# A change to a kernel

A Trainium2 kernel in raw Bass. Each change is traced through the code before it is run; then its result is given, and at the end why.

## The inputs

From the reference program:

~~~python
D_MODEL = 2048
BATCH = 1
SEQ = 256
DEPTH = 2
CHUNK = 64
N_MIXERS = 2
N_A = (DEPTH + N_MIXERS - 1) // N_MIXERS
N_B = DEPTH // N_MIXERS
NORM_EPS = 1e-6
SGU_BLOCK = 128
SGU_WIDTH = 2 * D_MODEL
SGU_GROUPS = 16
SGU_GROUP_DIM = SGU_WIDTH // SGU_GROUPS
MLA_HEADS = 16
Q_LORA_RANK = 448
KV_LORA_RANK = 512
QK_NOPE_DIM = 128
QK_ROPE_DIM = 64
V_HEAD_DIM = 128
MLA_WIDTH = MLA_HEADS * V_HEAD_DIM
ROPE_THETA = 10000.0
Q_BLOCK = 128
DEPTH_2 = 1
HG_HEADS = 8
HG_KDIM = 128
HG_VDIM = 128
HG_QF = HG_HEADS * HG_KDIM
HG_WIDTH = HG_HEADS * HG_VDIM
HG_CHUNK = 64
AT_HEADS = 16
AT_KV_HEADS = 2
AT_HEAD_DIM = 64
AT_GROUP = AT_HEADS // AT_KV_HEADS
AT_WIDTH = AT_HEADS * AT_HEAD_DIM
AT_KV_WIDTH = AT_KV_HEADS * AT_HEAD_DIM
WINDOW = 128
BLOCK = 128
D_FF = 4 * D_MODEL
EPS = 1e-6
SPLIT_SIZES = (HG_QF, HG_QF, HG_WIDTH, HG_WIDTH, AT_WIDTH, AT_KV_WIDTH, AT_KV_WIDTH, D_MODEL, D_MODEL)
D_IN = sum(SPLIT_SIZES)
_drawn_inputs = setup_inputs
def setup_inputs(seed=0):
    out = dict(first_inputs(seed))
    for name, value in second_inputs(seed + 1).items():
        if name != "x":
            out[name + "_2"] = value
    return out
def setup_inputs(seed=0):
    import zlib
    import numpy as np
    out = dict(_drawn_inputs(seed))
    spreads = {}
    factors = {'ada_b': 2.765,
     'sgu_norm_g': 5.411,
     'sgu_b_s': 4.506,
     'mla_q_norm_g': 7.779,
     'mla_kv_norm_g': 3.465,
     'q_norm_2': 3.831,
     'k_norm_2': 5.216,
     'sinks_2': 27.317}
    for name, (base, spread) in spreads.items():
        noise = np.random.default_rng([zlib.crc32(name.encode()), seed]).standard_normal(out[name].shape)
        drawn = base * np.exp(spread * noise) if base else spread * noise
        out[name] = __import__('jax').numpy.asarray(drawn.astype(out[name].dtype))
    for name, factor in factors.items():
        out[name] = (out[name] * factor).astype(out[name].dtype)
    return out
~~~

## The kernel

This version passes the check below. Parts that the changes do not touch are left out, as marked.

~~~python
from contextlib import ExitStack, contextmanager
import concourse.bass as bass
import numpy as np
from concourse import mybir
ALU = mybir.AluOpType
ACT = mybir.ActivationFunctionType
F32 = mybir.dt.float32
F32R = mybir.dt.float32r
BF16 = mybir.dt.bfloat16
U32 = mybir.dt.uint32
AX = mybir.AxisListType.X
P = 128
T = 2
S = 256
D = 2048
KT = D // P
W2 = 4096
NB = 512
EPS = 1e-6
RAWS = 4
CHUNKS = 4
CW = 1024
AHEAD = 3
LAND = 80
# ... lines 25 to 27 left out
C_ID, C_TRI, C_ROPE, C_MASK, C_DIST, C_SLOPE, C_END = 0, 128, 256, 512, 896, 1280, 1296
A_C, A_PRE, A_POST, A_MIX, A_FFN, A_KVG, A_ROWS = 0, 16, 48, 80, 96, 112, 116
# ... lines 30 to 50 left out
    def __init__(self, base=0):
        self.base, self.each, self.turn = base, 0, None
    def at(self, more=0):
        v = self.base + more
        return v if self.turn is None else self.turn * self.each + v
# ... lines 56 to 58 left out
        self.raw, self.chunk, self.acc, self.stg, self.tg, self.ada, self.nrm, self.dv, self.ac, self.po, self.head, self.swa, self.hg, self.sq, self.kept, self.bsq, self.sums = self.by.values()
# ... lines 60 to 69 left out
        c.turn, c.base = None, start[k] + n_turns * c.each
ADA_HEAD = 8
# ... lines 72 to 106 left out
def build(nc, d, out):
    ctx = ExitStack()
    with ctx:
        def sb(name, shape, dt=F32):
            return ctx.enter_context(nc.sbuf_tensor(name, shape, dt))
        def sem(name):
            return ctx.enter_context(nc.semaphore(name))
        cst = sb("cst", [P, C_END])
        va, vb = sb("va", [P, A_ROWS]), sb("vb", [P, B_ROWS])
        mod = sb("mod", [P, 2, 48])
        cond = sb("cond", [P, KT])
        hscale = sb("hscale", [P, KT])
# ... lines 119 to 121 left out
        ss, var, sd, rstd = (sb(k, [P, T]) for k in ("ss", "var", "sd", "rstd"))
        bss = sb("bss", [P, T, 4])
        xss = sb("xss", [P, T, 4])
        early = sb("early", [P, 1])
        cnt = sb("cnt", [P, T, 8, 6])
        agg, nmr = sb("agg", [P, 2 * T]), sb("nmr", [P, T])
        tick = sb("tick", [P, RAWS + 1])
        a_hi = ctx.enter_context(nc.sbuf_tensor("a_hi", [P, KT, S], F32R, align_bytes=2 * CW))
        a_lo = ctx.enter_context(nc.sbuf_tensor("a_lo", [P, KT, S], F32R, align_bytes=2 * CW))
# ... lines 131 to 135 left out
        raw = sb("raw", [P, RAWS, 2 * CW])
        stage = sb("stage", [P, T, NB])
        tf = sb("tf", [P, 2, NB])
        acc, acc_s, acc_b = sb("acc", [P, NB]), sb("acc_s", [P, NB]), sb("acc_b", [P, NB])
        with nc.sbuf_tensor("ws", [P, 16, P], F32) as ws, nc.sbuf_tensor("wt", [P, 16, P], F32) as wt, \
                nc.sbuf_tensor("gain", [P, W2], F32) as gain:
            xt = gain[:, :].rearrange("p (k s) -> p k s", k=KT)
        with ExitStack() as over:
            def ov(name, shape):
                return over.enter_context(nc.sbuf_tensor(name, shape, F32))
# ... lines 146 to 158 left out
            nrm = ov("nrm", [P, 3, T, 18])
            w_nm, w_sum, w_es, w_rec = (ov(k, [P, T]) for k in ("w_nm", "w_sum", "w_es", "w_rec"))
            h_n = ov("h_n", [P, 3, T])
        b_hi = ctx.enter_context(nc.sbuf_tensor("b_hi", [P, KT, S], F32R, align_bytes=2 * CW))
        b_lo = ctx.enter_context(nc.sbuf_tensor("b_lo", [P, KT, S], F32R, align_bytes=2 * CW))
# ... lines 164 to 178 left out
        m_t2 = tf[:, 0, 0:S]
        ident = cst[:, C_ID:C_ID + P]
        tri = cst[:, C_TRI:C_TRI + P]
        ps = ctx.enter_context(nc.psum_tensor("ps", [P, 8, NB], F32))
        landed = [sem(f"raw_landed{k}") for k in range(RAWS)]
        raw_free, hi_ready, lo_ready, chunk_used = (sem(k) for k in ("raw_free", "hi_ready", "lo_ready", "chunk_used"))
        acc_free, stage_free = sem("acc_free"), sem("stage_free")
        small_landed, x_landed, gain_landed, rows_landed = (sem(k) for k in ("small_landed", "x_landed", "gain_landed", "rows_landed"))
        set_up = sem("set_up")
        vec_turned, vec_kept, cond_ready = sem("vec_turned"), sem("vec_kept"), sem("cond_ready")
        ada_acc, ada_summed, ada_kept = sem("ada_acc"), sem("ada_summed"), sem("ada_kept")
        t_turned, t_kept, t_hi, t_lo = (sem(k) for k in ("t_turned", "t_kept", "t_hi", "t_lo"))
        n_ss, n_var, n_sd, n_rstd, n_out = (sem(k) for k in ("n_ss", "n_var", "n_sd", "n_rstd", "n_out"))
        v_ready, ln_done, sp_turned, sp_kept, sp_mixed, vm_act, vm_vec = (sem(k) for k in ("v_ready", "ln_done", "sp_turned", "sp_kept", "sp_mixed", "vm_act", "vm_vec"))
        gain_cols, gate_rows, x_updated = sem("gain_cols"), sem("gate_rows"), sem("x_updated")
        dv_step, po_step = sem("dv_step"), sem("po_step")
        c_ready, kr_kept = sem("c_ready"), sem("kr_kept")
        m_qn_kept, m_kn_kept, m_v_kept, m_roped, m_scored, m_maxed, m_exped, m_turned, m_ptk, m_pv, m_rcp, m_out = (
            sem(k) for k in ("m_qn_kept", "m_kn_kept", "m_v_kept", "m_roped", "m_scored", "m_maxed", "m_exped", "m_turned", "m_ptk", "m_pv", "m_rcp", "m_out"))
        y_ready = sem("y_ready")
        q_cur, w_scored, w_maxed, w_exped, w_turned, w_ptk, w_pv, w_rcp, w_out = (
            sem(k) for k in ("q_cur", "w_scored", "w_maxed", "w_exped", "w_turned", "w_ptk", "w_pv", "w_rcp", "w_out"))
        h_in, h_fg, h_log, h_turned, h_cumk, h_diff, h_exp, h_prod, h_amm, h_am, h_ktk, h_upd, h_st, h_om, h_sq, h_v1, h_sd1, h_done = (
            sem(f"h_{k}") for k in ("in", "fg", "log", "turned", "cumk", "diff", "exp", "prod", "amm", "am", "ktk", "upd", "st", "om", "sq", "v1", "sd1", "done"))
        q_ss, q_sd, q_normed, q_turned, q_kept = (sem(k) for k in ("q_ss", "q_sd", "q_normed", "q_turned", "q_kept"))
        stored, ws_landed, ln_scaled = sem("stored"), sem("ws_landed"), sem("ln_scaled")
        vu_done = sem("vu_done")
        block_sq, gate_kept, y_gated = sem("block_sq"), sem("gate_kept"), sem("y_gated")
        half_done, x_done = sem("half_done"), sem("x_done")
# ... lines 208 to 220 stand in the diff
        def whole(kts=4, width=NB):
            return lambda s: s[:, 0:kts * width].rearrange("p (k n) -> p k n", k=kts)
        def sp_block(sp, n, w, col, k0=0, slabs=4, ada=None, half=0):
            for g in range(slabs):
                load(sp, n, (whole(), kslab(w, k0 + g, col), LAND))
                if ada is not None and g % 2:
                    load(sp, n, (whole(), kslab(ada[0], 2 * half + g // 2, ada[1]), LAND))
        def sp_pairs(sp, n, w, col, n_turns, k0=0, slabs=4, ada=None):
            per = 8 * slabs // 4 + (4 if ada is not None else 0)
            with turns(sp, n, n_turns, raw=per) as i:
                for b in range(2):
                    a = None if ada is None else (ada[0], i * NB + ada[1])
                    sp_block(sp, n, w, i * (2 * NB) + (col + b * NB), k0, slabs, a, b)
        @block.sync
        def _(sp):
            n = Counts()
            sp.wait_ge(set_up, 2)
            sp.dma_start(cst[:, :], d["constants"]).then_inc(small_landed, 16)
            ra, rb = tf[:, 0, 0:P], tf[:, 0, P:2 * P]
# ... lines 240 to 250 left out
            for place, source in small:
                sp.dma_start(place, source).then_inc(small_landed, 16)
# ... lines 253 to 283 left out
            def head_parts(kind, i, e):
# ... lines 285 to 289 left out
                if kind == "z":
                    k0, col = i % 8 * 2, 1024 + i // 8 * NB
                    return [(lambda s: s[:, e * CW:(e + 1) * CW].rearrange("p (k n) -> p k n", k=2), wk[:, k0:k0 + 2, col:col + NB])]
                col, k0 = i // 2 * 1024, i % 2 * 2
# ... lines 294 to 327 left out
            for b in range(3):
                sp.wait_ge(stage_free, 2 + STAGED - 8 + 2 * (b + 1))
                sp.dma_start(o[:, :, b * NB:(b + 1) * NB], x[:, :, b * NB:(b + 1) * NB]).then_inc(stored, 16)
            for t, at in ((0, slice(D - NB, D)), (1, slice(D - NB, D - NB // 2))):
                sp.wait_ge(x_done, t + 1)
                sp.dma_start(o[:, t, at], x[:, t, at]).then_inc(stored, 16)
            sp.wait_ge(stored, 6 * 16)
        def hi_next(act, n, ahead=AHEAD):
# ... lines 336 to 340 left out
            act.wait_ge(landed[r % RAWS], here)
            act.wait_ge(chunk_used, n.chunk.at(ahead + 1))
            nc.scalar.activation(hi[:, q % CHUNKS, :], raw[:, r % RAWS, q % 2 * CW:(q % 2 + 1) * CW],
                                 ACT.Copy).then_inc(hi_ready, 1)
# ... lines 345 to 349 left out
        def act_result(act, n, dst, func=ACT.Copy, aset=None, width=NB, normed=False):
            act.wait_ge(chunk_used, n.chunk.at(CHUNKS))
            if normed:
                act.wait_ge(n_rstd, n.nrm.base)
            for t in range(T):
# ... lines 355 to 358 left out
                nc.scalar.activation(to, ps[:, 2 * s + t, 0:width], func, scale=rstd[:, t:t + 1] if normed else 1.0).then_inc(acc_free, 1)
# ... lines 360 to 362 left out
        def mla_out(act, h):
            act.wait_ge(m_pv, 1 + h + 1)
            act.wait_ge(m_rcp, h + 1)
            for t in range(T):
                nc.scalar.activation(v[:, t, D + h * P:D + (h + 1) * P], ps[:, 5, t * P:(t + 1) * P], ACT.Copy,
                                     scale=m_rec[:, t:t + 1]).then_inc(m_out, 1)
# ... lines 369 to 416 left out
        def act_squares(act, n, src, ready=None):
            for t in range(T):
                if ready is not None:
                    act.wait_ge(x_updated, ready + t + 1)
                one = src(t)
                if n.sq.base or t:
                    act.wait_ge(n_ss, n.sq.base + t)
                nc.scalar.activation(junk[:, 0:one.shape[-1]], one, ACT.Square, accum_out=ss[:, t:t + 1]).then_inc(n_ss, 1)
            n.sq.base += 2
        def act_root(act, n):
            act.wait_ge(n_var, n.nrm.base + 1)
            if n.nrm.base:
                act.wait_ge(n_rstd, n.nrm.base)
            nc.scalar.activation(sd[:, :], var[:, :], ACT.Sqrt).then_inc(n_sd, 1)
            n.nrm.base += 1
        def act_split(act, n, groups, dst, w=P, scale=None, modulated=False, fresh=False, bank=4):
            for g in range(groups):
                if modulated:
                    n.kept.base += 1
                    act.wait_ge(t_kept, n.kept.base)
                    source = tf[0:w, n.tg.base % 2, :]
                else:
                    act.wait_ge(t_turned, n.tg.base + 1)
                    source = ps[0:w, bank + n.tg.base % 2, :]
                if g == 0 and not fresh:
                    act.wait_ge(chunk_used, n.chunk.base + CHUNKS)
                if scale is None:
                    ins = nc.scalar.activation(dst[0:w, 2 * g:2 * g + 2, :], source.rearrange("p (k s) -> p k s", k=2), ACT.Copy)
                else:
                    for e in range(2):
                        ins = nc.scalar.activation(dst[0:w, 2 * g + e, :], source[:, e * S:(e + 1) * S], ACT.Copy, scale=scale(2 * g + e))
                ins.then_inc(t_hi, 1)
                n.tg.base += 1
        def act_tile_root(act, n, t):
            act.wait_ge(n_var, n.nrm.base + 1)
            act.wait_ge(n_rstd, n.nrm.base)
            nc.scalar.activation(sd[:, t:t + 1], var[:, t:t + 1], ACT.Sqrt).then_inc(n_sd, 1)
            n.nrm.base += 1
# ... lines 455 to 464 left out
        def act_pair(act, n, i, t, p, layer):
            act.wait_ge(t_turned, n.tg.base + 1)
            to = slice(t * P, (t + 1) * P)
            for e in range(2):
                k, bank = 2 * p + e, ps[:, 4 + i % 4, e * P:(e + 1) * P]
                if layer is None:
                    ins = nc.scalar.activation(a_hi[:, k, to], bank, ACT.Copy, scale=va[:, A_MIX + k:A_MIX + k + 1])
                else:
                    if i >= 4 and e == 0:
                        act.wait_ge(t_lo, n.tg.base - 3)
                    ins = nc.scalar.activation(turned_x[:, i % 4, e, :], bank, ACT.Identity,
                                               bias=mod[:, layer, k:k + 1], scale=hscale[:, k:k + 1])
            if layer is not None:
                ins.then_inc(t_kept, 1)
                n.kept.base += 1
                act.wait_ge(t_kept, n.kept.base)
                ins = nc.scalar.activation(a_hi[:, 2 * p:2 * p + 2, to], turned_x[:, i % 4, :, :], ACT.Copy)
            ins.then_inc(t_hi, 1)
            n.tg.base += 1
        @block.scalar
        def _(act):
# ... lines 486 to 512 stand in the diff
                    act.wait_ge(centred, 1)
                for t in range(T):
                    piece = v[:, t, g * NB:(g + 1) * NB]
                    nc.scalar.activation(piece, piece, ACT.Identity, bias=nmr[:, t:t + 1], scale=rstd[:, t:t + 1]).then_inc(ln_scaled, 1)
            def gelu(j):
                for t in range(T):
                    act.wait_ge(stage_free, 2 + PARTIAL - 2 * PHASE_W + 2 * j + t + 1)
                    place = v[:, t, j * NB:(j + 1) * NB] if j < 8 else y[:, t, (j - 8) * NB:(j - 7) * NB]
                    nc.scalar.activation(place, place, ACT.Gelu).then_inc(rounded, 1)
            hi_next(act, n, 0)
            modulated(0)
            for k in range(1, AHEAD):
                hi_next(act, n, k)
            for p in range(PHASES):
                for j in range(PHASE_W):
# ... lines 528 to 530 left out
                    if p < 3 and j == 9:
                        modulated(p + 1)
# ... lines 533 to 596 left out
            act.wait_ge(scales, 5)
# ... lines 598 to 626 left out
            def keys_kept():
                act.wait_ge(chunk_used, n.chunk.base + 1 + CHUNKS)
                for e in range(2):
                    nc.scalar.activation(m_kn[:, e * NB:(e + 1) * NB], ps[:, e, :], ACT.Copy).then_inc(m_kn_kept, 1)
            def values_kept(g):
                act.wait_ge(m_pv, 1 + 4 * g)
                for t in range(T):
                    nc.scalar.activation(m_v[:, t, :], ps[:, t, :], ACT.Copy).then_inc(m_v_kept, 1)
            def query_kept():
                nc.scalar.activation(m_qn, ps[:, 4, 0:S], ACT.Copy).then_inc(m_qn_kept, 1)
# ... lines 637 to 730 left out
            def head_roots(k):
                h0, h1 = QK_HEADS[k]
                act.wait_ge(q_ss, k + 1)
                nc.scalar.activation(nrm[:, 1, :, h0:h1], nrm[:, 0, :, h0:h1], ACT.Sqrt).then_inc(q_sd, 1)
# ... lines 735 to 741 left out
            def mixed_turn(half, i, first=False, last=False):
                for e in range(2):
# ... lines 744 to 754 left out
                    for t in range(T):
                        nc.scalar.activation(y[:, t, bass.ds(i * P + (1024 + half * 512 + e * 64), 64)],
                                             ps[:, 6, t * 64:(t + 1) * 64], ACT.Copy, scale=w_rec[:, t:t + 1]).then_inc(w_out, 1)
# ... lines 758 to 765 left out
                nc.scalar.activation(h_v[:, :, :], part(2), ACT.Copy).then_inc(acc_free, 2)
# ... lines 767 to 771 left out
                nc.scalar.activation(h_cum[:, :], ps[:, 5, 0:S], ACT.Copy).then_inc(h_cumk, 1)
                act.wait_ge(h_diff, n.hg.at(1))
                nc.scalar.activation(h_e[:, 0, :], h_d[:, 0, :], ACT.Exp).then_inc(h_exp, 1)
                nc.scalar.activation(h_e[:, 1, :], h_d[:, 0, :], ACT.Exp, scale=-1.0).then_inc(h_exp, 1)
                nc.scalar.activation(h_e[:, 2, :], h_cum[:, :], ACT.Exp).then_inc(h_exp, 1)
                nc.scalar.activation(h_e[:, 3, :], h_d[:, 1, :], ACT.Exp, scale=-1.0).then_inc(h_exp, 1)
                act_steps(act, n, 3)
                act.wait_ge(h_amm, n.hg.at(1))
                nc.scalar.activation(h_kt[:, :, :], ps[:, 7, 0:S].rearrange("p (t c) -> p t c", t=T), ACT.Copy).then_inc(h_ktk, 1)
# ... lines 781 to 803 left out
            gained = lambda g: act_split(act, n, 1, b_hi[:, 2 * g:2 * g + 2, :], fresh=True,
                                         scale=lambda k: va[:, A_FFN + 2 * g + k:A_FFN + 2 * g + k + 1])
# ... lines 806 to 867 left out
        def raw_done(dve, n):
            k = n.raw.base % RAWS
            nc.vector.memset(tick[:, k:k + 1], 0.0).then_inc(raw_free, 1)
            n.raw.base += 1
# ... lines 872 to 875 left out
        def ada_sum(dve, n, a, out=acc, chains=(ps[:, 6, :], acc_b[:, :])):
            k = n.raw.base % RAWS
            here = LAND * (n.raw.base // RAWS + 1)
            if n.raw.turn is not None:
                here = n.raw.turn * (LAND // RAWS * n.raw.each) + here
            dve.wait_ge(landed[k], here)
            for j in range(4):
                w, c = raw[:, k, j * NB:(j + 1) * NB], cond[:, 4 * a + j:4 * a + j + 1]
                to = chains[j % 2]
                if a or j >= 2:
                    dve.wait_ge(dv_step, n.dv.at(-1))
                    ins = nc.vector.scalar_tensor_tensor(out=out[:, :] if a == j == 3 else to, in0=w, scalar=c, in1=to, op0=ALU.mult, op1=ALU.add)
                else:
                    if n.sums.base:
                        dve.wait_ge(ada_acc, n.sums.at())
                    ins = nc.vector.tensor_scalar(to, w, c, None, ALU.mult)
                ins.then_inc(dv_step, 1)
                n.dv.base += 1
            if a == 3:
                dve.wait_ge(dv_step, n.dv.at())
                nc.vector.tensor_tensor(out[:, :], chains[0], out[:, :], ALU.add).then_inc(ada_acc, 1)
# ... lines 897 to 903 stand in the diff
            for s in range(k):
                if not last or s < k - AHEAD:
                    lo_next(dve, n)
                if ada and n.chunk.base % 4 == 0:
                    ada_sum(dve, n, n.chunk.base // 4 % 4)
                n.chunk.base += 1
        def dve_root(dve, n, width):
            nc.vector.tensor_scalar(var[:, :], ss[:, :], 1.0 / width, EPS, ALU.mult, ALU.add).then_inc(n_var, 1)
            dve.wait_ge(n_sd, n.nrm.base + 1)
            nc.vector.reciprocal(rstd[:, :], sd[:, :]).then_inc(n_rstd, 1)
            n.nrm.base += 1
            dve.wait_ge(n_rstd, n.nrm.base)
# ... lines 916 to 924 left out
        def dve_split(dve, n, groups, hi_to, lo_to, w=P, scale=None, bank0=4):
            for g in range(groups):
# ... lines 927 to 929 left out
                if scale is None:
                    ins = nc.vector.tensor_tensor(lo_to[0:w, k:k + 2, :], bank.rearrange("p (k s) -> p k s", k=2),
                                                  hi_to[0:w, k:k + 2, :].bitcast(F32), ALU.subtract)
                else:
                    for e in range(2):
                        ins = nc.vector.scalar_tensor_tensor(out=lo_to[0:w, k + e, :], in0=bank[:, e * S:(e + 1) * S], scalar=scale(k + e),
                                                             in1=hi_to[0:w, k + e, :].bitcast(F32), op0=ALU.mult, op1=ALU.subtract)
                ins.then_inc(t_lo, 1)
                n.tg.base += 1
        def dve_split_modulated(dve, n, groups, hi_to, lo_to, scale, shift):
            def rest(g):
                dve.wait_ge(t_hi, g + 1)
                k = 2 * (g - first)
                nc.vector.tensor_tensor(lo_to[:, k:k + 2, :], tf[:, g % 2, :].rearrange("p (k s) -> p k s", k=2),
                                        hi_to[:, k:k + 2, :].bitcast(F32), ALU.subtract).then_inc(t_lo, 1)
            first = n.tg.base
            for g in range(first, first + groups):
                dve.wait_ge(t_turned, g + 1)
                if g >= 2:
                    dve.wait_ge(t_lo, g - 1)
# ... lines 950 to 953 left out
                ins.then_inc(t_kept, 1)
# ... lines 955 to 969 left out
        def norm_x(dve, n):
            dve_norm(dve, n, D)
            for t in range(T):
                nc.vector.tensor_scalar(y[:, t, :], x[:, t, :], rstd[:, t:t + 1], None, ALU.mult).then_inc(n_out, 1)
        def dve_blocks_turning(dve, n, hi_to, lo_to, ada=None):
# ... lines 975 to 997 left out
        def dve_tile_rstd(dve, n, t):
            dve.wait_ge(n_sd, n.nrm.base + 1)
            nc.vector.reciprocal(rstd[:, t:t + 1], sd[:, t:t + 1]).then_inc(n_rstd, 1)
            n.nrm.base += 1
            dve.wait_ge(n_rstd, n.nrm.base)
# ... lines 1003 to 1005 left out
        def dve_x_update(dve, t, b):
            at = slice(b * NB, (b + 1) * NB)
            nc.vector.scalar_tensor_tensor(out=x[:, t, at], in0=y[:, t, at], scalar=rstd[:, t:t + 1], in1=x[:, t, at],
                                           op0=ALU.mult, op1=ALU.add).then_inc(x_updated, 1)
        def dve_x_normal(dve, t, b):
            at = slice(b * NB, (b + 1) * NB)
            nc.vector.tensor_scalar(y[:, t, at], x[:, t, at], rstd[:, t:t + 1], None, ALU.mult).then_inc(n_out, 1)
        def dve_pair(dve, n, i, t, p, layer):
            dve.wait_ge(t_hi, n.tg.base + 1)
            to = slice(t * P, (t + 1) * P)
            if layer is None:
                for e in range(2):
                    k = 2 * p + e
                    ins = nc.vector.scalar_tensor_tensor(out=a_lo[:, k, to], in0=ps[:, 4 + i % 4, e * P:(e + 1) * P],
                                                         scalar=va[:, A_MIX + k:A_MIX + k + 1], in1=a_hi[:, k, to].bitcast(F32),
                                                         op0=ALU.mult, op1=ALU.subtract)
            else:
                ks = slice(2 * p, 2 * p + 2)
                ins = nc.vector.tensor_tensor(a_lo[:, ks, to], turned_x[:, i % 4, :, :], a_hi[:, ks, to].bitcast(F32), ALU.subtract)
            ins.then_inc(t_lo, 1)
            n.tg.base += 1
        def keep_gate(dve, layer):
            dve.wait_ge(gate_rows, layer + 1)
            nc.vector.tensor_copy(grow, ps[:, 4:8, :].rearrange("p a b -> p (a b)")).then_inc(gate_kept, 1)
        def gate_cols(dve, n, layer):
            nc.vector.tensor_tensor(gpost[:, :], mod[:, layer, 32:48], va[:, A_POST + 16 * layer:A_POST + 16 * layer + 16],
                                    ALU.mult).then_inc(gain_cols, 1)
        @block.vector
        def _(dve):
            n = Counts()
# ... lines 1036 to 1057 stand in the diff
                nc.vector.tensor_tensor(mod[:, 0, k4], mod[:, 0, k4], vb[:, B_ADA + 4 * p:B_ADA + 4 * p + 4], ALU.add)
                then(dve, n, nc.vector.tensor_tensor(mod[:, 0, c4], mod[:, 0, c4], vb[:, B_ADA + 16 + 4 * p:B_ADA + 20 + 4 * p], ALU.add))
                nc.vector.scalar_tensor_tensor(out=hscale[:, k4], in0=mod[:, 0, c4], scalar=1.0,
                                               in1=va[:, A_PRE + 4 * p:A_PRE + 4 * p + 4], op0=ALU.add, op1=ALU.mult).then_inc(scales, 1)
            def split(p):
                n.kept.base += 2
                for g in range(2 * p, 2 * p + 2):
                    dve.wait_ge(t_hi, g + 1)
                    nc.vector.tensor_tensor(a_lo[:, 2 * g:2 * g + 2, :], tf[:, g % 2, :].rearrange("p (k s) -> p k s", k=2),
                                            a_hi[:, 2 * g:2 * g + 2, :].bitcast(F32), ALU.subtract).then_inc(t_lo, 1)
                    n.tg.base += 1
            def stats(j):
                for t in range(T):
                    dve.wait_ge(rounded, 2 * j + t + 1)
                    nc.vector.bn_stats(cnt[:, t, j, :], v[:, t, j * NB:(j + 1) * NB]).then_inc(v_ready, 1)
            def phase_sum(m):
# ... lines 1074 to 1082 stand in the diff
            lo_next(dve, n, 2)
            for p in range(PHASES):
                for j in range(PHASE_W):
                    lo_next(dve, n)
                    n.chunk.base += 1
                    phase_sum(p * PHASE_W + j + 1)
                    lo_next(dve, n)
                    n.chunk.base += 1
                    n.acc.base += 2
                    if j in (5, 8):
                        ada_keep(dve, n, 0, (4 * p + 4 if p < 3 else 32) + ((16 if p < 3 else 4) if j == 8 else 0))
                    if p == 1 and 1 <= j < 5:
# ... lines 1095 to 1098 left out
                    if p < 3 and j == 8:
                        modulated(p + 1)
# ... lines 1101 to 1110 left out
                    if p == 3 and j == 10:
                        dve.wait_ge(n_sd, n.nrm.base + 1)
                        nc.vector.reciprocal(rstd[:, :], sd[:, :]).then_inc(n_rstd, 1)
                        n.nrm.base += 1
                        dve.wait_ge(n_rstd, n.nrm.base)
                        nc.vector.scalar_tensor_tensor(out=nmr[:, :], in0=agg[:, :].rearrange("p (t k) -> p t k", k=2)[:, :, 0], scalar=-1.0,
                                                       in1=rstd[:, :], op0=ALU.mult, op1=ALU.mult).then_inc(centred, 1)
# ... lines 1118 to 1151 left out
            dve.wait_ge(ada_kept, 1 + n.ada.base)
            then(dve, n, nc.vector.tensor_tensor(mod[:, 1, 0:32], mod[:, 1, 0:32], vb[:, B_ADA + 48:B_ADA + 80], ALU.add))
            nc.vector.scalar_tensor_tensor(out=hscale[:, :], in0=mod[:, 1, 16:32], scalar=1.0, in1=va[:, A_PRE + 16:A_PRE + 32],
                                           op0=ALU.add, op1=ALU.mult).then_inc(scales, 1)
# ... lines 1156 to 1207 left out
            for t in range(T):
                nc.vector.tensor_scalar(ckv[t], ckv[t], rstd[:, t:t + 1], None, ALU.mult).then_inc(c_ready, 1)
# ... lines 1210 to 1215 left out
            for t in range(T):
                nc.vector.tensor_scalar(cq[t], cq[t], rstd[:, t:t + 1], None, ALU.mult).then_inc(c_ready, 1)
# ... lines 1218 to 1291 left out
            dve.wait_ge(ada_kept, 1 + n.ada.base)
# ... lines 1293 to 1365 left out
            def head_squares(k, evicted=None):
                h0, h1 = QK_HEADS[k]
                dve.wait_ge(acc_free, n.acc.base + 4 if evicted is None else evicted)
# ... lines 1369 to 1373 left out
                nc.vector.tensor_scalar(nrm[:, 0, :, h0:h1], nrm[:, 0, :, h0:h1], 1.0 / 64, EPS, ALU.mult, ALU.add).then_inc(q_ss, 1)
# ... lines 1375 to 1488 left out
            gained = lambda g: dve_split(dve, n, 1, b_hi[:, 2 * g:2 * g + 2, :], b_lo[:, 2 * g:2 * g + 2, :],
                                         scale=lambda k: va[:, A_FFN + 2 * g + k:A_FFN + 2 * g + k + 1])
# ... lines 1491 to 1551 left out
        def _(pool):
            n = Counts()
            pool.sem_inc(raw_free, RAWS)
# ... lines 1555 to 1557 left out
            for first in (ada_kept, m_pv, h_done, w_scored):
                pool.sem_inc(first, 1)
# ... lines 1560 to 1562 left out
            nc.gpsimd.memset(tf[:, :, :], 0.0).then_inc(set_up, 1)
# ... lines 1564 to 1660 left out
        def three(out_, x_hi, x_lo, w_hi, w_lo, start, stop, weights_first=False):
            mm = nc.tensor.matmul
            if weights_first:
                mm(out_, w_hi, x_hi, start=start, stop=False)
                mm(out_, w_hi, x_lo, start=False, stop=False)
                return mm(out_, w_lo, x_hi, start=False, stop=stop)
            mm(out_, x_hi, w_hi, start=start, stop=False)
            mm(out_, x_hi, w_lo, start=False, stop=False)
            return mm(out_, x_lo, w_hi, start=False, stop=stop)
        def pe_chunk(pe, n, x2, s, k0, kts, width, first, last):
            c = n.chunk.base % CHUNKS
            pe.wait_ge(hi_ready, n.chunk.at(1))
            for t in range(T):
                for j in range(kts):
                    w = slice(j * (CW // kts), j * (CW // kts) + width)
                    for x, begins in ((x2[0], first and j == 0), (x2[1], False)):
                        nc.tensor.matmul(ps[:, 2 * s + t, 0:width], x[:, k0 + j, t * P:(t + 1) * P], hi[:, c, w], start=begins, stop=False)
            pe.wait_ge(lo_ready, n.chunk.at(1))
            for t in range(T):
                for j in range(kts):
                    w = slice(j * (CW // kts), j * (CW // kts) + width)
                    ins = nc.tensor.matmul(ps[:, 2 * s + t, 0:width], x2[0][:, k0 + j, t * P:(t + 1) * P], lo[:, c, w],
                                           start=False, stop=last and j == kts - 1)
            ins.then_inc(chunk_used, 1)
            n.chunk.base += 1
        def pe_block(pe, n, x2, kts=KT, k0=0, step=2, width=NB, extra=None, place=lambda k: k, ends=True):
            pe.wait_ge(acc_free, n.acc.at(2))
            s = n.acc.base // 2 % 2
            for c in range(kts // step):
                pe_chunk(pe, n, x2, s, place(k0 + c * step), step, width, c == 0, ends and (c + 1) * step == kts)
                if extra and c in extra:
# ... lines 1692 to 1698 stand in the diff
            ins.then_inc(ada_summed, 1)
            n.ada.base += 1
        def pe_pairs(pe, n, x2, n_turns, ada=False, gate=False):
            def columns():
                if gate:
                    pe.wait_ge(gate_kept, 1)
                pe_ada(pe, n)
            with turns(pe, n, n_turns, chunk=16, acc=4, ada=int(ada)):
                pe_block(pe, n, x2)
                pe_block(pe, n, x2, extra={6: columns} if ada else None)
        def pe_turn(pe, n, groups, src, w=P, modulated=False, wait=True):
            for g in range(groups):
                if g >= 2 and modulated:
                    pe.wait_ge(t_kept, n.kept.base - 1)
                elif g >= 2:
                    pe.wait_ge(t_lo, n.tg.base - 1)
                n.kept.base += int(modulated)
                for e in range(2):
                    for t in range(T):
                        a = src(t, 2 * g + e)
                        ins = nc.tensor.transpose(ps[0:w, 4 + n.tg.base % 2, e * S + t * P:e * S + (t + 1) * P], a, ident)
                ins.then_inc(t_turned, 1)
                n.tg.base += 1
            if wait:
                pe.wait_ge(t_lo, n.tg.base)
        def pe_group(pe, n, src, g, sem, count, bank=4):
            pe.wait_ge(sem, count)
            pe.wait_ge(t_lo, n.tg.base - 1)
            for e in range(2):
                for t in range(T):
                    ins = nc.tensor.transpose(ps[:, bank + n.tg.base % 2, e * S + t * P:e * S + (t + 1) * P], src(t, 2 * g + e), ident)
            ins.then_inc(t_turned, 1)
            n.tg.base += 1
        def pe_blocks_turning(pe, n, x2, src, ready, ada=False, stays=False):
            for b in range(4):
                def group(e, b=b):
                    g = 2 * b + e
                    pe.wait_ge(stage_free, 2 + ready + 2 * (b + 1))
                    if n.tg.base >= 2:
                        pe.wait_ge(t_lo, n.tg.base - 1)
# ... lines 1739 to 1741 left out
                    ins.then_inc(t_turned, 1)
                    n.tg.base += 1
                extra = {2: lambda: group(0), 5: lambda: group(1)}
# ... lines 1745 to 1747 left out
            pe.wait_ge(t_lo, n.tg.base)
# ... lines 1749 to 1761 left out
        def pe_by_tiles(pe, n, x2, s, places, kts=2, width=NB, begins=False, ends=False, tells=False, before=None):
            for t in range(T):
                for c, k0 in enumerate(places):
                    if before and (t, c) in before:
                        before[t, c]()
                    ins = pe_tile_chunk(pe, n, x2, s, k0, kts, width, t, c, begins and c == 0, ends and c == 3)
# ... lines 1768 to 1772 left out
        def pe_pair(pe, n, i, t, p, normal, free, freed):
            pe.wait_ge(n_out, normal)
            if i >= 4:
                pe.wait_ge(free, freed + i - 3)
            for e in range(2):
                k = 2 * p + e
                ins = nc.tensor.transpose(ps[:, 4 + i % 4, e * P:(e + 1) * P], y[:, t, k * P:(k + 1) * P], ident)
            ins.then_inc(t_turned, 1)
            n.tg.base += 1
        def pe_gate_rows(pe, layer):
            pe.wait_ge(gain_cols, layer + 1)
            for k in range(KT):
                ins = nc.tensor.matmul(ps[:, 4 + k // 4, k % 4 * P:(k % 4 + 1) * P], gpost[:, k:k + 1].broadcast_to([P, P]), ident,
                                       start=True, stop=True)
            ins.then_inc(gate_rows, 1)
        def cols(buf, k0=0):
            return lambda t, k: buf[:, t, k0 + k * P:k0 + (k + 1) * P]
        @block.tensor
        def _(pe):
            n = Counts()
            mm = nc.tensor.matmul
            A, B = (a_hi, a_lo), (b_hi, b_lo)
            pe.wait_ge(small_landed, 160)
# ... lines 1796 to 1818 stand in the diff
                        if j == 0:
                            pe.wait_ge(ws_landed, 16)
                        if j:
                            pe.wait_ge(sp_kept, j)
                        for e in range(4):
                            ins = nc.tensor.transpose(ps[:, 4, e * P:(e + 1) * P], ws[:, 4 * j + e, :], ident)
                        ins.then_inc(sp_turned, 1)
            pe.wait_ge(sp_kept, 4)
            def spatial(g):
                done = SPATIAL.index(g)
                for t in range(T):
                    pe.wait_ge(ln_done, 2 * done + t + 1)
                    pe.wait_ge((vm_act, vm_vec)[t], done)
                    for e in range(2):
                        k = 2 * g + e
                        ins = mm(ps[:, 4 + t, e * S:(e + 1) * S], wt[:, k, :], v[:, t, k * S:(k + 1) * S], start=True, stop=True)
                    ins.then_inc(sp_mixed, 1)
            pe.wait_ge(wt_zero, 1)
            for b in range(4):
                extra = {1: lambda: spatial(b), 4: lambda: spatial(4 + b)}
                if b % 2:
                    extra[6] = lambda: pe_ada(pe, n)
                pe_block(pe, n, A, extra=extra)
            pe.wait_ge(vm_act, 8)
            pe.wait_ge(vm_vec, 8)
            pe_blocks_turning(pe, n, A, cols(v), PARTIAL, ada=True)
            pe_pairs(pe, n, A, 2, ada=True)
            pe_blocks_turning(pe, n, B, cols(v, D), PARTIAL + 16, ada=True, stays=True)
            pe.wait_ge(ada_kept, 1 + n.ada.base)
# ... lines 1848 to 1872 left out
            split = lambda i: pe.wait_ge(t_lo, split0 + i + 1)
# ... lines 1874 to 1887 left out
            def latent(count, src, w=P):
                pe.wait_ge(c_ready, count)
                pe.wait_ge(t_lo, n.tg.base)
# ... lines 1891 to 1901 left out
            def keys(g):
                pe.wait_ge(t_lo, n.tg.base)
# ... lines 1904 to 1932 left out
            def scores(h):
# ... lines 1934 to 1936 left out
                if h % 4 == 0:
                    pe.wait_ge(ada_kept, n.ada.at(1))
# ... lines 1939 to 1943 left out
            def turn(h):
# ... lines 1945 to 1948 left out
            def values(h):
# ... lines 1950 to 1955 left out
                mm(ps[:, 5, P:2 * P], m_pt[:, 2 * P:3 * P], vh[1], start=False, stop=True).then_inc(m_pv, 1)
# ... lines 1957 to 1960 left out
            pe.wait_ge(t_lo, n.tg.base)
# ... lines 1962 to 1987 left out
            pe.wait_ge(t_lo, n.tg.base)
# ... lines 1989 to 1991 left out
            def last_turned():
                pe.wait_ge(t_lo, n.tg.base)
                pe.wait_ge(ada_kept, 1 + n.ada.base)
# ... lines 1995 to 2007 left out
            split_of = lambda i: pe.wait_ge(t_lo, turned0 + i + 1)
# ... lines 2009 to 2016 left out
            def heads_turned(first, last):
                pe.wait_ge(q_normed, 2 if first == 0 else 3)
# ... lines 2019 to 2028 left out
            def turned_head(g, src):
# ... lines 2030 to 2032 left out
                ins.then_inc(t_turned, 1)
# ... lines 2034 to 2038 left out
            def mixed_turn(half, last=False):
                def w_scores(e):
# ... lines 2041 to 2044 left out
                    mm(ps[:, 4, P:3 * P], qt_cur[r, P:S], kt_all[r, half, :], start=True, stop=True).then_inc(w_scored, 1)
# ... lines 2046 to 2050 left out
                def w_values():
# ... lines 2052 to 2056 left out
                    mm(ps[:, 6, 64:128], swa_pt[:, 2 * P:3 * P], vv[1], start=False, stop=True).then_inc(w_pv, 1)
# ... lines 2058 to 2095 left out
                extra = {1: h_turns, 3: h_pairs, 4: h_states, 5: h_outputs}
# ... lines 2097 to 2110 left out
            def attention_turned(g):
                pe.wait_ge(w_out, 2 + 32)
                pe.wait_ge(t_lo, heads0 + g - 3)
                turned_head(g, cols(y, 1024))
            def heads_split(g, more=None):
                if more is not None:
                    attention_turned(more)
                pe.wait_ge(t_lo, heads0 + g + 1)
# ... lines 2119 to 2127 left out
            for b in range(4):
                if b:
                    extra = {2: lambda: added(2 * b - 2), 5: lambda: added(2 * b - 1)}
                else:
                    extra = {3: lambda: mixed(6), 4: lambda: mixed(7), 5: lambda: pe.wait_ge(t_lo, n.tg.base)}
                pe_block(pe, n, A, extra=extra)
            for b in range(4):
                pe_block(pe, n, B, extra=None if b else
                         {0: lambda: pe.wait_ge(t_lo, n.tg.base), 3: lambda: added(6), 4: lambda: added(7),
                          5: lambda: pe.wait_ge(t_lo, n.tg.base)})
# ... lines 2138 to 2169 left out
~~~

## The check

Each version is built for the chip and then run in the instruction-level simulator with its race detector on. The run must end, and the outputs must be finite and agree with the reference within bounds. A version can fail by a data race, a semaphore race, a deadlock, NaN or inf, wrong values, a read of memory that it has not written, or a refusal by the build. The simulator fills memory that was never written with NaN and refuses most reads of bytes that still belong to an earlier tile.

## Change 1, to the kernel above

~~~diff
--- before.py
+++ after.py
@@ -208,13 +208,17 @@
         xt_kept, rounded, scales, centred = sem("xt_kept"), sem("rounded"), sem("scales"), sem("centred")
         lb_diff, lb_exp, h_gn, h_kf = (sem(k) for k in ("lb_diff", "lb_exp", "h_gn", "h_kf"))
         wt_zero, h_a_zero = sem("wt_zero"), sem("h_a_zero")
+        slab_used, xt_vec, tf_vec = sem("slab_used"), sem("xt_vec"), sem("tf_vec")
         lb_ready = sem("lb_ready")
         block = ctx.enter_context(nc.Block())
         def kslab(w, r, col, width=NB, kts=4):
             return w.rearrange("(k p) n -> p k n", p=P)[:, kts * r:kts * (r + 1), bass.ds(col, width)]
         def load(sp, n, *parts):
             k = n.raw.base % RAWS
-            sp.wait_ge(raw_free, n.raw.at(1))
+            if n.raw.turn is None and RAWS <= n.raw.base < ADA_HEAD + RAWS:
+                sp.wait_ge(slab_used, n.raw.base - RAWS + 1)
+            else:
+                sp.wait_ge(raw_free, n.raw.at(1))
             for place, source, adds in parts:
                 sp.dma_start(place(raw[:, k, :]), source).then_inc(landed[k], adds)
             n.raw.base += 1
@@ -486,27 +490,32 @@
             n = Counts()
             for t in range(T):
                 act.dma_start(x[:, t, :], d["x"][0, t * P:(t + 1) * P, :]).then_inc(x_landed, 16)
+            act.wait_ge(x_landed, 32)
+            act_squares(act, n, lambda t: x[:, t, :])
             act.wait_ge(vec_kept, 1)
             nc.scalar.activation(cond[:, :], va[:, A_C:A_C + KT], ACT.Silu).then_inc(cond_ready, 1)
-            act.wait_ge(x_landed, 32)
-            act_squares(act, n, lambda t: x[:, t, :])
             act_root(act, n)
             act.wait_ge(n_rstd, n.nrm.base)
-            for t in range(T):
-                nc.scalar.activation(y[:, t, :], x[:, t, :], ACT.Copy, scale=rstd[:, t:t + 1]).then_inc(n_out, 1)
-            for g in range(8):
+            nc.scalar.activation(y[:, 0, :], x[:, 0, :], ACT.Copy, scale=rstd[:, 0:1]).then_inc(n_out, 1)
+            for g in range(0, 8, 2):
                 act.wait_ge(t_turned, g + 1)
-                nc.scalar.activation(xt[:, 2 * g:2 * g + 2, :], ps[:, 3 + g % 2, :].rearrange("p (k s) -> p k s", k=2), ACT.Copy).then_inc(xt_kept, 1)
+                nc.scalar.activation(xt[:, 2 * g:2 * g + 2, :], ps[:, 0, :].rearrange("p (k s) -> p k s", k=2), ACT.Copy).then_inc(xt_kept, 1)
             def modulated(p):
                 act.wait_ge(scales, p + 1)
                 if p:
                     act.wait_ge(t_lo, 2 * p)
-                for g in range(2 * p, 2 * p + 2):
+                    act.wait_ge(xt_vec, 4)
+                for g in range(2 * p, 2 * p + 2 if p else 1):
                     for k in range(2 * g, 2 * g + 2):
                         ins = nc.scalar.activation(tf[:, g % 2, k % 2 * S:(k % 2 + 1) * S], xt[:, k, :], ACT.Identity,
                                                    bias=mod[:, 0, k:k + 1], scale=hscale[:, k:k + 1])
-                    ins.then_inc(t_kept, 1)
-                act_split(act, n, 2, a_hi[:, 4 * p:4 * p + 4, :], modulated=True, fresh=True)
+                    ins.then_inc(t_kept, 1 if p else 2)
+                if p == 0:
+                    act_split(act, n, 1, a_hi[:, 0:2, :], modulated=True, fresh=True)
+                    act.wait_ge(tf_vec, 1)
+                    act_split(act, n, 1, a_hi[:, 2:4, :], modulated=True, fresh=True)
+                else:
+                    act_split(act, n, 2, a_hi[:, 4 * p:4 * p + 4, :], modulated=True, fresh=True)
             def scaled(k):
                 g = SPATIAL[k]
                 if k == 0:
@@ -897,7 +906,7 @@
                 n.sums.base += 1
             raw_done(dve, n)
         def ada_keep(dve, n, layer, col, bank=7, at=0):
-            dve.wait_ge(ada_summed, n.ada.at(1))
+            dve.wait_ge(ada_summed, n.ada.at(-1))
             nc.vector.tensor_copy(mod[:, layer, bass.ds(col, 4)], ps[:, bank, at:at + 4]).then_inc(ada_kept, 1)
             n.ada.base += 1
         def dve_steps(dve, n, k, last=False, ada=False):
@@ -1036,22 +1045,24 @@
             dve.wait_ge(vec_turned, 1)
             nc.vector.tensor_copy(va[:, :], ps[:, 4, 0:A_ROWS]).then_inc(vec_kept, 1)
             nc.vector.tensor_copy(vb[:, :], ps[:, 4, P:P + B_ROWS]).then_inc(vec_kept, 1)
-            dve.wait_ge(cond_ready, 1)
             early = (ps[:, 6, :], ps[:, 5, :])
-            ada_sum(dve, n, 0, acc, early)
             n.sq.base += 2
             dve.wait_ge(n_ss, n.sq.base)
             nc.vector.tensor_scalar(var[:, :], ss[:, :], 1.0 / D, EPS, ALU.mult, ALU.add).then_inc(n_var, 1)
-            ada_sum(dve, n, 1, acc, early)
             dve.wait_ge(n_sd, n.nrm.base + 1)
             nc.vector.reciprocal(rstd[:, :], sd[:, :]).then_inc(n_rstd, 1)
             n.nrm.base += 1
-            ada_sum(dve, n, 2, acc, early)
-            ada_sum(dve, n, 3, acc, early)
-            for a in range(3):
-                ada_sum(dve, n, a, acc_s, early)
-            ada_keep(dve, n, 0, 0)
-            ada_sum(dve, n, 3, acc_s, early)
+            dve.wait_ge(n_rstd, n.nrm.base)
+            nc.vector.tensor_scalar(y[:, 1, :], x[:, 1, :], rstd[:, 1:2], None, ALU.mult).then_inc(n_out, 1)
+            for g in range(1, 8, 2):
+                dve.wait_ge(t_turned, g + 1)
+                nc.vector.tensor_copy(xt[:, 2 * g:2 * g + 2, :], ps[:, 1, :].rearrange("p (k s) -> p k s", k=2)).then_inc(xt_vec, 1)
+            dve.wait_ge(slab_used, ADA_HEAD)
+            nc.vector.tensor_copy(mod[:, 0, 0:32].rearrange("p (c k) -> p c k", c=2)[:, :, 0:4],
+                                  ps[:, 4:8, 0:2].rearrange("p q c -> p c q")).then_inc(ada_kept, 2)
+            n.ada.base += 2
+            nc.vector.memset(tick[:, 0:1], 0.0).then_inc(raw_free, ADA_HEAD)
+            n.raw.base += ADA_HEAD
             def modulated(p):
                 dve.wait_ge(ada_kept, 1 + n.ada.base)
                 k4, c4 = slice(4 * p, 4 * p + 4), slice(16 + 4 * p, 20 + 4 * p)
@@ -1074,9 +1085,13 @@
                 j = m % PHASE_W
                 if m < FIRST and j < PHASE_A:
                     ada_sum(dve, n, j % 4, (acc, acc_s)[j // 4], early)
+            modulated(0)
+            dve.wait_ge(scales, 1)
+            dve.wait_ge(xt_vec, 4)
+            for k in range(2, 4):
+                ins = nc.vector.tensor_scalar(tf[:, 1, k % 2 * S:(k % 2 + 1) * S], xt[:, k, :], hscale[:, k:k + 1], mod[:, 0, k:k + 1], ALU.mult, ALU.add)
+            ins.then_inc(tf_vec, 1)
             lo_next(dve, n, 0)
-            ada_keep(dve, n, 0, 16)
-            modulated(0)
             split(0)
             lo_next(dve, n, 1)
             phase_sum(0)
@@ -1692,7 +1707,7 @@
                     extra[c]()
             n.acc.base += 2
         def pe_ada(pe, n, acc=acc, bank=7, at=0):
-            pe.wait_ge(ada_acc, n.ada.at(1))
+            pe.wait_ge(ada_acc, n.ada.at(-1))
             pe.wait_ge(ada_kept, n.ada.at(1))
             for q in range(4):
                 ins = nc.tensor.matmul(ps[:, bank, at + q:at + q + 1], acc[:, q * P:(q + 1) * P], ones[:, :], start=True, stop=True)
@@ -1796,23 +1811,40 @@
             nc.tensor.transpose(ps[:, 4, 0:A_ROWS], tf[0:A_ROWS, 0, 0:P], cst[0:A_ROWS, C_ID:C_ID + A_ROWS])
             nc.tensor.transpose(ps[:, 4, P:P + B_ROWS], tf[0:B_ROWS, 0, P:2 * P], cst[0:B_ROWS, C_ID:C_ID + B_ROWS]).then_inc(vec_turned, 1)
             pe.wait_ge(vec_kept, 2)
-            pe.wait_ge(n_out, 2)
-            for g in range(8):
+            pe.wait_ge(cond_ready, 1)
+            def slab_product(a):
+                pe.wait_ge(landed[a % RAWS], LAND * (a // RAWS + 1))
+                for r in range(4):
+                    for q in range(4):
+                        k = 4 * (a % 4) + r
+                        ins = mm(ps[:, 4 + q, a // 4:a // 4 + 1], raw[:, a % RAWS, r * NB + q * P:r * NB + (q + 1) * P], cond[:, k:k + 1],
+                                 start=k == 0, stop=k == KT - 1)
+                ins.then_inc(slab_used, 1)
+            def x_turned(g):
                 if g >= 2:
-                    pe.wait_ge(xt_kept, g - 1)
+                    pe.wait_ge(xt_vec if g % 2 else xt_kept, g // 2)
                 for k in range(2 * g, 2 * g + 2):
                     for t in range(T):
-                        ins = nc.tensor.transpose(ps[:, 3 + g % 2, k % 2 * S + t * P:k % 2 * S + (t + 1) * P], y[:, t, k * P:(k + 1) * P], ident)
+                        ins = nc.tensor.transpose(ps[:, g % 2, k % 2 * S + t * P:k % 2 * S + (t + 1) * P], y[:, t, k * P:(k + 1) * P], ident)
                 ins.then_inc(t_turned, 1)
-            pe_ada(pe, n)
-            pe_ada(pe, n, acc_s)
-            pe.wait_ge(xt_kept, 8)
+            slab_product(0)
+            slab_product(1)
+            pe.wait_ge(n_out, 2)
+            for a, groups in ((2, (0, 1, 2)), (3, (3, 4, 5)), (4, (6, 7))):
+                for g in groups:
+                    x_turned(g)
+                slab_product(a)
+            for a in range(5, ADA_HEAD):
+                slab_product(a)
+            n.ada.base += 2
+            pe.wait_ge(xt_kept, 4)
+            pe.wait_ge(xt_vec, 4)
             for p in range(PHASES):
                 n.tg.base += 2
                 n.kept.base += 2
-                pe.wait_ge(t_lo, n.tg.base)
+                pe.wait_ge(t_lo, n.tg.base - 1)
                 for j in range(PHASE_W):
-                    pe_block(pe, n, A, kts=4, k0=4 * p)
+                    pe_block(pe, n, A, kts=4, k0=4 * p, extra=None if j else {0: lambda: pe.wait_ge(t_lo, n.tg.base)})
                     if j in (3, 7):
                         pe_ada(pe, n, acc if j == 3 else acc_s)
                     if p == 1 and j < 4:
~~~

### Trace

1. Hunks in order.
- Three new semaphores: `slab_used`, `xt_vec`, `tf_vec`. `load` waits on `slab_used` for raw indices 4 to 11.
- ACT: squares move before the `vec_kept` wait. ACT makes only y tile 0 and the even `xt` groups, from bank 0. Phase 0 modulates group 0 only, and group 1 comes through `tf_vec`.
- `ada_keep` and `pe_ada` use `at(-1)`.
- DVE drops eight `ada_sum` calls and makes y tile 1, the odd `xt` groups from bank 1, a copy of banks 4 to 7 into `mod`, and one `raw_free` increment of 8. `modulated(0)` and a group 1 modulation move ahead of `lo_next(dve, n, 0)`.
- PE: `slab_product` into banks 4 to 7, `x_turned` into banks 0 and 1, and a relaxed `t_lo` wait.

2. Do the raw slots stay protected? Indices 0 to 3 wait `raw_free` 1 to 4, which the Pool's `sem_inc(raw_free, RAWS)` gives. Index 4 waits `slab_used` 1, index 7 waits 4, index 11 waits 8; in each case the product of the slab four earlier has ended, since the increment sits on its last matmul. Index 12 waits `raw_free` 13 = 4 + 8 + 1, the first later `raw_done`, for index 8 in the same slot. PE waits `landed[a % 4]` at 80 for a = 0..3 and 160 for 4..7, the same values that `ada_sum` used. The counts agree.

3. Is the product right? `raw[:, a % 4, r*NB + q*P ...]` is K-tile 4(a%4)+r, column block q, multiplied by `cond[:, k]` with N = 1. Slabs 0 to 3 accumulate in column 0 of banks 4 to 7 and slabs 4 to 7 in column 1. At a = 4, k = 0 sets `start`, which clears the bank's written-bits; the Trainium skill's PSUM page says that data stays, and column 0's group is already closed. The copy maps (c, q) to `mod[:, 0, 16c + q]`, the columns 0 to 3 and 16 to 19 of the two removed `ada_keep` calls. Both sides are [128, 2, 4]. fp32 operands and a PSUM read by DVE are legal.

4. Removed waits: DVE lost `cond_ready`. Its first `cond` read is now in `phase_sum`, after `slab_used` 8; PE waited `cond_ready` 1 before any product, so that is ordered. Bank 4 held the turned vectors, and PE waits `vec_kept` 2 before overwriting it.

5. Normalisation. ACT increments `n_ss` twice, DVE writes `var`, ACT takes the root, DVE writes `rstd` and waits `n_rstd` 1 before y tile 1. DVE's read of x is ordered by `x_landed`, ACT, then `n_ss`. `n_out` 2 needs both engines' increments, so neither alone satisfies it. The squares now run before `vec_kept`; the definition of `junk` is left out, so any alias there cannot be checked. It is 2048 wide.

6. Transposes: g = 0, 2, 4, 6 use bank 0 and ACT waits `t_turned` 1, 3, 5, 7; g = 1, 3, 5, 7 use bank 1 and DVE waits 2, 4, 6, 8. Reuse: g = 2 waits `xt_kept` 1, g = 3 waits `xt_vec` 1, g = 7 waits `xt_vec` 3. Before `pe_block` writes banks 0 and 1, PE waits 4 on each. No two engines share a bank unordered. The accumulation groups open meanwhile are in banks 4 to 7. For deadlock: slabs 0 and 1 need only loads and `cond`; group 2 needs ACT's first copy, which needs group 0. The chain proceeds.

7. Ada counts. After the copy, `ada_kept` = 1 + 2 = 3 and both engines' `n.ada.base` = 2. `modulated(0)` waits 1 + 2 = 3. The first later `pe_ada` waits `ada_acc` at(-1) = 1, the first remaining sum, and `ada_kept` at(1) = 3. The first `ada_keep` waits `ada_summed` 1. `n.sums.base` starts at 0, so the first sum skips its `ada_acc` wait. Its writes to banks 5 and 6 come after DVE's own read, which `ada_kept` 3 confirmed complete. `dv_step` and `n.dv` both shrink together.

8. Can the two memsets of `tick[:, 0:1]` race, the new one and index 8's `raw_done`? Index 8's load no longer depends on `raw_free`. However, `modulated(0)` lies between and its `then` call steps through a later DVE instruction, and the DVE queue is strict FIFO. The existing code relies on this too: the `k4` add carries no increment, and ACT's read of it is covered by the later `scales`. That closes it.

9. Phase 0 modulation. ACT waits `scales` 1, writes `tf[:, 0]` from `xt` tiles 0 and 1, and adds 2 to `t_kept`. Is ACT's own `xt` write complete by then? `scales` follows `slab_used` 8, behind `x_turned(6)`, which waited `xt_kept` 3; group 0 is covered. The first `act_split` waits `t_kept` 1 and writes `a_hi[:, 0:2]`; then `tf_vec` 1; the second has tg = 1, reads `tf[:, 1]`, waits `t_kept` 2 and writes `a_hi[:, 2:4]`. DVE waits `scales` 1 and `xt_vec` 4, then computes x*hscale + mod for tiles 2 and 3, the same formula. `tf_vec` precedes `lo_next(0)`, so ACT's wait cannot circle back; ACT's `hi_next(0)` needs raw index 8 and a free chunk only.

10. Later phases: p = 1 reads groups 2 and 3; ACT waits `xt_vec` 4 for the odd one, and `xt_kept` 3 is already implied for groups 2 and 4. For p = 3, group 6 is ACT's own write, ahead of ACT's `t_hi` increments that DVE's `t_lo` answered. Overwriting `tf` waits `t_lo` 2p. Does a left-out line wait `xt_kept` 8? None is printed, and it cannot be judged.

11. PE's relaxed wait: p = 0 waits `t_lo` 1, chunk 0 uses tiles 0 and 1, which are group 0; the extra at c = 0 waits `t_lo` 2 before chunk 1 uses tiles 2 and 3. p = 3 waits 7, then 8, for tiles 12, 13 then 14, 15. The lambda runs inside the same iteration, so `n.tg.base` is current.

12. No fault is found. The riskiest new access is ACT's read of DVE-written `tf[:, 1]`, closed by `act.wait_ge(tf_vec, 1)`. The remaining doubt is left-out lines that might alias `junk` or count `xt_kept`. The forecast is a pass.

Verdict before the run: it passes the check (chance of passing: 82 in 100).

### Result

The version passed the check. It also gave the right result on a Trainium2 chip.

## Why change 1 passed

A near version failed with a data race:

~~~text
PsumBankConflict: PSUM bank conflict (core 0): DVE READ(ps) and the earlier PE WRITE(ps) both use PSUM bank 4, partitions 0-31, and nothing orders them: the earlier instruction is PE instruction #107 and engine DVE is only synchronized with PE instructions through #98.
Prior Instruction I-11618 :  PE Matmult out=[dt.float32@ps_set+2049:[[4096, 128], [1, 1]]] in=[dt.float32@cond_set+2:[[16, 128], [1, 1]], dt.float32@raw_set+1024:[[8192, 128], [1, 128]]] start_tensor_calc=False stop_tensor_calc=False tile_size=(128, 128) tile_position=(0, 0) 
[cut]
~~~

From that version to this one:

~~~diff
--- before.py
+++ after.py
@@ -1058,8 +1058,8 @@
                 dve.wait_ge(t_turned, g + 1)
                 nc.vector.tensor_copy(xt[:, 2 * g:2 * g + 2, :], ps[:, 1, :].rearrange("p (k s) -> p k s", k=2)).then_inc(xt_vec, 1)
-            for first in range(2):
-                dve.wait_ge(slab_used, 4 * first + 4)
-                nc.vector.tensor_copy(mod[:, 0, 16 * first:16 * first + 4], ps[:, 4:8, first]).then_inc(ada_kept, 1)
-                n.ada.base += 1
+            dve.wait_ge(slab_used, ADA_HEAD)
+            nc.vector.tensor_copy(mod[:, 0, 0:32].rearrange("p (c k) -> p c k", c=2)[:, :, 0:4],
+                                  ps[:, 4:8, 0:2].rearrange("p q c -> p c q")).then_inc(ada_kept, 2)
+            n.ada.base += 2
             nc.vector.memset(tick[:, 0:1], 0.0).then_inc(raw_free, ADA_HEAD)
             n.raw.base += ADA_HEAD
~~~

PE accumulates slabs 4 to 7 into column 1 of banks 4 to 7, the banks that hold the finished column 0 of slabs 0 to 3. DVE must move both columns to `mod`. The easiest break is a DVE read of these banks between the halves.

The line that prevents it is `dve.wait_ge(slab_used, ADA_HEAD)`. PE raises `slab_used` on the last matmul of each slab, so 8 means that no product is left, and one copy takes `ps[:, 4:8, 0:2]`.

The near version waited `4 * first + 4` and copied column `first` by itself. Its message names a PE matmul writing `ps_set+2049`, which is bank 4, column 1. Its inputs `cond_set+2` and `raw_set+1024` give slab 4, r = 2, q = 0, the ninth matmul of that slab. DVE was ordered only through #98, and 98 + 9 = 107, so #98 is the last transpose of group 7, known to DVE by `t_turned` 8. The DVE read is the `first = 0` copy, since the `first = 1` copy waits `slab_used` 8, which PE raises only after #107. Different columns do not help: the message refuses the shared bank, and the Trainium skill's PSUM page likewise says that disjoint columns of one bank × quadrant collide. The near version on a chip: not run.

The trace in hindsight. The forecast was right. The deciding place got only partial treatment: step 3 checked the copy's columns and mapping, and step 9 noted that `scales` follows `slab_used` 8, but no step asked whether DVE's read of banks 4 to 7 could meet PE's writes there. Step 6 examined banks 0 and 1 and merely mentioned that groups were open in banks 4 to 7. Step 12 ranked `tf[:, 1]` as the riskiest access, while the near version failed at the bank read. Steps 5 and 10 left doubts on unprinted lines, `junk` and a possible wait for `xt_kept` 8; the pass settles both for this version under this check. Step 8 rested partly on `then`, whose body is left out.

To carry over. When PE accumulates several columns in one PSUM bank and another engine copies them out, check that the copy's wait covers PE's last write to that bank, not just the last write to the column being read, or that PE waits for the copy before it writes that bank again.
